# A change to a kernel

A Trainium2 kernel in Tile for eight cores. Each change is traced through the code before it is run; then its result is given, and at the end why.

## The inputs

From the reference program:

~~~python
D_MODEL = 1024
BATCH = 1
SEQ = 256
DEPTH = 2
HEAD_DIM = 64
ATTN_HEADS = 8
ATTN_WIDTH = ATTN_HEADS * HEAD_DIM
GLA_HEADS = 4
GLA_DK = 64
GLA_DV = 128
GLA_K_WIDTH = GLA_HEADS * GLA_DK
GLA_V_WIDTH = GLA_HEADS * GLA_DV
GLA_GATE_RANK = 16
GLA_TAU = 16.0
GLA_CHUNK = 64
MIX_WIDTH = ATTN_WIDTH + GLA_V_WIDTH
IN_WIDTH = 3 * ATTN_WIDTH + 2 * GLA_K_WIDTH + 2 * GLA_V_WIDTH + GLA_GATE_RANK
D_FF = -(-8 * D_MODEL // (3 * 256)) * 256
ROPE_THETA = 500000.0
ROPE_DIM = HEAD_DIM // 4
DILATED_PATTERNS = ((128, 1), (512, 4), (2048, 16))
N_PATTERNS = len(DILATED_PATTERNS)
N_KEYS = DILATED_PATTERNS[0][0] // DILATED_PATTERNS[0][1] + 1
Q_BLOCK = 128
RMS_EPS = 1e-6
kernel_name = "hymba_dilated_gla_hybrid"
F32 = jnp.float32
_drawn_inputs = setup_float32
def setup_float32(seed: int = 0) -> dict:
    key = jax.random.key(0)
    ks = jax.random.split(key, 16)
    L, D = DEPTH, D_MODEL
    def nrm(k, shape, fan_in):
        return jax.random.normal(k, shape, F32) * (fan_in ** -0.5)
    def gain(k, shape):
        return 1.0 + 0.05 * jax.random.normal(k, shape, F32)
    return {
        "x": jax.random.normal(ks[0], (BATCH, SEQ, D), F32),
        "mix_pre_norm": gain(ks[1], (L, D)),
        "mix_post_norm": gain(ks[2], (L, D)),
        "ffn_pre_norm": gain(ks[3], (L, D)),
        "ffn_post_norm": gain(ks[4], (L, D)),
        "w_in": nrm(ks[5], (L, D, IN_WIDTH), D),
        "gla_w_gate_up": nrm(ks[6], (L, GLA_GATE_RANK, GLA_K_WIDTH), GLA_GATE_RANK),
        "gla_b_gate": 0.1 * jax.random.normal(ks[7], (L, GLA_K_WIDTH), F32),
        "gla_out_norm": gain(ks[8], (L, GLA_V_WIDTH)),
        "attn_out_norm": gain(ks[9], (L, ATTN_WIDTH)),
        "w_out": nrm(ks[10], (L, MIX_WIDTH, D), MIX_WIDTH),
        "w_gate": nrm(ks[11], (L, D, D_FF), D),
        "w_up": nrm(ks[12], (L, D, D_FF), D),
        "w_down": nrm(ks[13], (L, D_FF, D), D_FF),
    }
def setup_float32(seed=0):
    import zlib
    import numpy as np
    out = dict(_drawn_inputs(seed))
    spreads = {}
    factors = {}
    for name, (base, spread) in spreads.items():
        noise = np.random.default_rng([zlib.crc32(name.encode()), seed]).standard_normal(out[name].shape)
        drawn = base * np.exp(spread * noise) if base else spread * noise
        out[name] = __import__('jax').numpy.asarray(drawn.astype(out[name].dtype))
    for name, factor in factors.items():
        out[name] = (out[name] * factor).astype(out[name].dtype)
    return out
def setup_inputs():
    return {k: jnp.asarray(v).astype(jnp.bfloat16) for k, v in setup_float32(0).items()}
~~~

## The kernel

This version passes the check below.

~~~python
import numpy as np
import ml_dtypes
import concourse.bass as bass
from concourse import mybir
A = mybir.ActivationFunctionType
O = mybir.AluOpType
BF = mybir.dt.bfloat16
F32 = mybir.dt.float32
CORES = ("core_a", "core_b", "hbm")
PAIRS = ("core_a", "core_b")
EPS = 1e-6
GROUPS = [list(range(8))]
def input_shard_spec():
    return {
        "x": (None, CORES, None),
        "gla_w_gate_up": (None, None, PAIRS),
        "gla_b_gate": (None, PAIRS),
        "gla_out_norm": (None, CORES),
        "attn_out_norm": (None, CORES),
        "w_gate": (None, None, CORES),
        "w_up": (None, None, CORES),
        "w_down": (None, CORES, None),
    }
def _decay_patterns():
    u = np.arange(128)[:, None]
    t = np.arange(128)[None, :]
    def level(half):
        mid = (t // (2 * half)) * 2 * half + half - 1
        return np.where(t > mid, (u > mid) & (u <= t), (u > t) & (u <= mid)) / 16.0
    ref = (t // 8) * 8 + 3
    base = (((u > ref) & (u <= t)).astype(float) - ((u > t) & (u <= ref))) / 16.0
    early, late = (u > t) / 16.0, (u <= t) / 16.0
    return np.concatenate(
        [early, level(8), base, -base, late, level(64), level(32), level(16), level(16)], axis=1
    )
def _block_masks():
    s = np.arange(128)[:, None]
    t = np.arange(128)[None, :]
    eight = (s // 16 == t // 16) & (s % 16 < 8) & (t % 16 >= 8)
    base = (s // 8 == t // 8) & (s <= t)
    return np.concatenate([eight, base], axis=1).astype(float)
def _rope():
    inv = 500000.0 ** (-(np.arange(8) * 2.0) / 16.0)
    ang = np.arange(256)[None, :] * inv[:, None]
    cos, sin = np.ones((64, 256)), np.zeros((64, 256))
    cos[0:8] = cos[8:16] = np.cos(ang)
    sin[0:8], sin[8:16] = np.sin(ang), -np.sin(ang)
    return np.concatenate([np.concatenate([cos / 8, cos]), np.concatenate([sin / 8, sin])], axis=1)
def _attn_mask():
    q = np.arange(256)[:, None]
    k = np.arange(256)[None, :]
    d = q - k
    mult = ((d >= 0) & (d <= 128)).astype(int) + ((d >= 0) & (d % 4 == 0)) + ((d >= 0) & (d % 16 == 0))
    m = np.where(mult > 0, np.log(np.maximum(mult, 1)), -30000.0)
    m = np.concatenate([m[0:128, 0:128], m[128:256, :]], axis=1)
    high = m.astype(ml_dtypes.bfloat16).astype(np.float64)
    return np.concatenate([high, m - high], axis=1)
def _square_consts():
    swap = np.zeros((128, 128))
    for base in (0, 64):
        for i in range(8):
            swap[base + i + 8, base + i] = 1
            swap[base + i, base + i + 8] = 1
    ones_d = np.full((128, 128), 1.0 / 1024)
    ones_h = np.zeros((128, 128))
    ones_h[0:64, 0:64] = 1.0 / 128
    ones_h[64:128, 64:128] = 1.0 / 512
    return np.concatenate([swap, ones_d, ones_h], axis=1)
def kernel(tc, ins, outs):
    nc = tc.nc
    E = mybir.EngineType
    with tc.sbuf_pool(name="const", bufs=1) as cp, tc.sbuf_pool(name="wts", bufs=1) as wp, \
            tc.sbuf_pool(name="work", bufs=2) as sp, tc.psum_pool(name="psum", bufs=7) as pp, \
            tc.psum_pool(name="pmain", bufs=1) as pm, \
            tc.manual_schedule(engines={E.PE, E.Activation, E.DVE}):
        _body(tc, ins, outs[0], cp, wp, sp, pp, pm)
def _body(tc, ins, out, cp, wp, sp, pp, pm):
    nc = tc.nc
    V, S, T, G = nc.vector, nc.scalar, nc.tensor, nc.gpsimd
    sync = mybir.DependencyInfo(mybir.DependencyClass.Sync, mybir.DependencyReason.DATA)
    LNEXP, SILU = "natural_log_exp_and_others", "silu_and_others"
    act = S.activation
    bf = lambda a: np.ascontiguousarray(a).astype(ml_dtypes.bfloat16)
    d_sq = nc.inline_tensor(bf(_square_consts()), name="c_sq")
    d_dec = nc.inline_tensor(bf(_decay_patterns()), name="c_dec")
    d_msk = nc.inline_tensor(bf(_block_masks()), name="c_msk")
    d_rope = nc.inline_tensor(bf(_rope()), name="c_rope")
    d_att = nc.inline_tensor(bf(_attn_mask()), name="c_att")
    def ps(cols=512, name="ps", dt=F32):
        return pp.tile([128, cols], dt, name=name, tag="ps")
    pid = nc.sync.partition_id()
    x_rows = cp.tile([32, 1024], BF, name="x_rows")
    S.dma_start(out=x_rows[:], in_=ins["x"][0, :, :])
    grow = [cp.tile([16, 128], BF, name="grow0"), cp.tile([50, 128], BF, name="grow1")]
    norm_rows = lambda n: ins[n].rearrange("l (k p) -> (l k) p", p=128)
    S.dma_start(out=grow[0][:], in_=norm_rows("mix_pre_norm"))
    sq_c = cp.tile([128, 384], BF, name="sq_c")
    S.dma_start(out=sq_c[:], in_=d_sq[:])
    swap, ones_d, ones_h = (sq_c[:, 128 * i:128 * i + 128] for i in range(3))
    ident = cp.tile([128, 128], BF, name="ident")
    G.memset(ident[:], 1.0)
    G.affine_select(ident[:], ident[:], [[1, 128]], O.is_equal, 0.0, base=0, channel_multiplier=-1)
    ident = ident[:]
    S.preload_act_table_set(LNEXP)
    dec = cp.tile([128, 1152], BF, name="dec")
    msk = cp.tile([128, 2, 128], BF, name="msk")
    rope = cp.tile([128, 2, 256], BF, name="rope")
    att = cp.tile([128, 2, 384], BF, name="att")
    w_in, w_g, w_u, w_d, w_o, w_gu = [], [], [], [], [], []
    def dma(after, **kw):
        i = nc.sync.dma_start(**kw)
        if after is not None:
            tc.add_manual_dep(i.ins, after.ins.name, sync, reason="paced load")
    def load_w_in(l, after):
        w = wp.tile([128, 8, 8, 64], BF, name=f"w_in{l}")
        src = ins["w_in"][l].rearrange("(k p) c -> p k c", p=128)
        gu = cp.tile([81, 64], BF, name=f"w_gu{l}")
        own = pid * 64
        pair = (pid // 2) * 64
        dma(after, out=w[:, :, 5, 0:16], in_=src[:, :, 3072:3088])
        dma(after, out=w[:, :, 4, :], in_=src[:, :, bass.ds(own + 2560, 64)])
        w_in.append(w[:].rearrange("p k a c -> p k (a c)"))
        w_gu.append(gu)
        cols = {0: own, 1: own + 512, 6: pair + 1536, 7: pair + 1792, 2: own + 1024, 3: own + 2048}
        def rest(after, which):
            for c in which:
                dma(after, out=w[:, :, c, :], in_=src[:, :, bass.ds(cols[c], 64)])
                if c == 0:
                    dma(after, out=gu[64:80, :], in_=ins["gla_w_gate_up"][l])
                    dma(after, out=gu[80:81, :], in_=ins["gla_b_gate"][l:l + 1, :])
        return rest
    def load_w_out(l, after, first):
        if first:
            w_o.append(wp.tile([128, 8, 1024], BF, name=f"w_out{l}"))
        r = 0 if first else 4
        for half, base in ((0, 512), (1, 0)):
            dma(after, out=w_o[l][64 * half:64 * half + 64, r:r + 4],
                in_=ins["w_out"][l, base + 64 * r:base + 64 * r + 256, :].rearrange("(r p) d -> p r d", p=64))
    def load_ffn_in(l, after, to, name):
        t = wp.tile([128, 8, 352], BF, name=f"{name}{l}")
        dma(after, out=t[:], in_=ins[name][l].rearrange("(k p) c -> p k c", p=128))
        to.append(t)
    def load_ffn_down(l, after):
        wd = wp.tile([128, 3, 1024], BF, name=f"w_d{l}")
        dma(after, out=wd[:, 0:2, :], in_=ins["w_down"][l, 0:256, :].rearrange("(f p) d -> p f d", p=128))
        dma(after, out=wd[0:96, 2, :], in_=ins["w_down"][l, 256:352, :])
        w_d.append(wd)
    rest_w_in = load_w_in(0, None)
    def load_constants(after):
        rest_w_in(after, (0, 1, 6, 7))
        dma(after, out=rope[:], in_=d_rope[:].rearrange("p (a t) -> p a t", a=2))
        dma(after, out=dec[:], in_=d_dec[:])
        rest_w_in(after, (2, 3))
        dma(after, out=att[:], in_=d_att[:].rearrange("p (a t) -> p a t", a=2))
        dma(after, out=msk[:], in_=d_msk[:].rearrange("p (a t) -> p a t", a=2))
        for i, n in enumerate(("mix_post_norm", "ffn_pre_norm", "ffn_post_norm")):
            dma(after, out=grow[1][16 * i:16 * i + 16, :], in_=norm_rows(n))
        dma(after, out=grow[1][48:50, 0:64], in_=ins["gla_out_norm"][:, :])
        dma(after, out=grow[1][48:50, 64:128], in_=ins["attn_out_norm"][:, :])
    eps = cp.tile([128, 1], F32, name="eps")
    V.memset(eps[:], EPS)
    gscale = cp.tile([128, 1], F32, name="gscale")
    V.memset(gscale[0:64], 0.125)
    V.memset(gscale[64:128], 1.0)
    glow = cp.tile([96, 256], BF, name="glow")
    V.memset(glow[64:96], 1.0)
    warm = cp.tile([128, 640], BF, name="warm")
    V.memset(warm[:], 0.0)
    psm = pm.tile([128, 3, 128], F32, name="psm")
    V.memset(psm[:], 0.0)
    pay = cp.tile([128, 8, 64], BF, name="pay")
    def keep_warm(n, rhs=None):
        junk = ps(512, "junk")
        for _ in range(n):
            r = warm[:, 128:640] if rhs is None else rhs
            T.matmul(junk[:, 0:r.free_size()], warm[:, 0:128], r, start=True, stop=True)
    one = cp.tile([1, 1], F32, name="one")
    V.memset(one[:], 1.0)
    rsx = cp.tile([128, 256], F32, name="rsx")
    G.memset(rsx[64:128], 1.0)
    gains = cp.tile([128, 66], F32, name="gains")
    gg = cp.tile([128, 24], F32, name="gg")
    h = cp.tile([128, 8, 32], F32, name="h")
    px = ps(256, "px", BF)
    for k in range(8):
        T.transpose(px[:, 32 * k:32 * k + 32], x_rows[:, 128 * k:128 * k + 128], ident[0:32, 0:32])
    pg = ps(128, "pg", BF)
    T.transpose(pg[:, 0:16], grow[0][:], ident[0:16, 0:16])
    V.tensor_copy(gains[:, 0:16], pg[:, 0:16])
    def transpose_gains():
        pg = ps(128, "pg", BF)
        T.transpose(pg[:, 0:50], grow[1][:], ident[0:50, 0:50])
        V.tensor_copy(gains[:, 16:66], pg[:, 0:50])
        V.tensor_tensor(gg[:, 0:16], gains[:, 16:32], gains[:, 32:48], O.mult)
        V.tensor_tensor(gg[:, 16:24], gains[:, 48:56], gains[:, 8:16], O.mult)
    def bc(g, lo=0, n=8):
        return g[:, lo:lo + n].unsqueeze(2).to_broadcast([128, n, 32])
    def gain(kind, l, lo=0, n=8):
        return bc(gains, kind * 16 + l * 8 + lo, n)
    def over(rs, n=8):
        return rs[:].unsqueeze(1).to_broadcast([128, n, 32])
    rs_made = []
    def rstd(squares):
        pn = ps(32, "pn")
        for i, (sq, n) in enumerate(squares):
            for k in range(n):
                T.matmul(pn[:], ones_d, sq[:, k, :], start=i == 0 and k == 0,
                         stop=i == len(squares) - 1 and k == n - 1)
        lg = sp.tile([128, 32], F32, name="lg")
        act(lg[:], pn[:], A.Ln, bias=eps[:])
        rs = sp.tile([128, 32], F32, name="rs")
        rs_made.append(act(rs[:], lg[:], A.Exp, scale=-0.5))
        return rs
    def exchange(parts, name, shape, **kw):
        got = [sp.tile(s, p.dtype, name=f"{name}{i}") for i, (p, s) in enumerate(zip(parts, shape))]
        with tc.collective(replica_groups=GROUPS, shared_outs=[g[:] for g in got], sems=len(parts)) as cc:
            incs = []
            for g, p, sem in zip(got, parts, cc.sems):
                incs.append(cc.remote_dma_broadcast_einops(g[:], p[:], remote_sem=sem, **kw))
            for g, sem, inc in zip(got, cc.sems, incs):
                cc.wait_inc(sem, inc, acquire=[g[:]])
        return got
    GATHER = dict(repeat="R p f -> S p R f")
    def gather(parts, squares, early, loads, rs=None):
        ag = [sp.tile([128, 8, 64], BF, name=f"ag{i}") for i in range(4)]
        rsf = sp.tile([128, 8, 32], F32, name="rsf")
        with tc.collective(replica_groups=GROUPS, shared_outs=[a[:] for a in ag] + [rsf[:]], sems=5) as cc:
            for i in range(4):
                inc = cc.remote_dma_broadcast_einops(ag[i][:], parts[i][:], remote_sem=cc.sems[i], **GATHER)
                cc.wait_inc(cc.sems[i], inc, acquire=[ag[i][:]])
            early(ag)
            rs = rstd(squares) if rs is None else rs
            loads(rs_made[-1])
            inc = cc.remote_dma_broadcast_einops(rsf[:], rs[:], remote_sem=cc.sems[4], **GATHER)
            cc.wait_inc(cc.sems[4], inc, acquire=[rsf[:]])
        return ag, rsf[:].rearrange("p r t -> p (r t)")
    def chunk(ag, k):
        return ag[k // 2][:, :, 32 * (k % 2):32 * (k % 2) + 32]
    def proj(out_, w, lo, n, ag, ks=range(8)):
        for k in ks:
            m = T.matmul(out_, w[:, k, lo:lo + n], chunk(ag, k), start=k == 0, stop=k == 7)
        return m
    parts = []
    for i in range(4):
        hn = sp.tile([128, 64], BF, name=f"hn{i}")
        m = V.tensor_tensor(hn[:].rearrange("p (k t) -> p k t", k=2),
                            px[:, 64 * i:64 * i + 64].rearrange("p (k t) -> p k t", k=2), gain(0, 0, 2 * i, 2), O.mult)
        parts.append(hn)
    load_constants(m)
    sq = sp.tile([128, 8, 32], BF, name="sq")
    act(sq[:].rearrange("p k t -> p (k t)"), px[:], A.Square)
    V.tensor_copy(h[:], px[:].rearrange("p (k t) -> p k t", k=8))
    rs0 = rstd([(sq, 8)])
    squares = None
    def post_norm(half, kind, l, both, hg, keep, each=2, dt=BF, update=True):
        pw, mg, own, squares = [], [], [], []
        for i in range(2):
            p = half(i)
            pw.append(p)
            sq = sp.tile([128, 4, 32], BF, name=f"sqh{i}")
            act(sq[:], p, A.Square)
            squares.append((sq, 4))
            g = sp.tile([128, 4, 32], dt, name=f"mg{i}")
            V.tensor_tensor(g[:], p, bc(both, 4 * i, 4), O.mult)
            mg.append(g)
        if update:
            for i in range(2):
                g = sp.tile([128, 4, 32], F32, name=f"m1{i}")
                V.tensor_tensor(g[:], pw[i], gain(kind, l, 4 * i, 4), O.mult)
                own.append(g)
        rs = rstd(squares)
        keep_warm(keep)
        parts = []
        for i in range(0, 8, each):
            a, b = i // 4, i % 4
            t = sp.tile([128, each, 32], mg[0].dtype, name=f"t{i}")
            V.tensor_tensor(t[:], mg[a][:, b:b + each], over(rs, each), O.mult)
            hn = sp.tile([128, 32 * each], BF, name=f"hn{i // each}")
            V.tensor_tensor(hn[:].rearrange("p (k t) -> p k t", k=each), t[:], hg[:, i:i + each], O.add)
            parts.append(hn)
        new = []
        def finish():
            for i in range(2):
                g = own[i]
                V.tensor_tensor(g[:], g[:], over(rs, 4), O.mult)
                V.tensor_tensor(h[:, 4 * i:4 * i + 4], h[:, 4 * i:4 * i + 4], g[:], O.add)
                sq = sp.tile([128, 4, 32], BF, name=f"sqn{i}")
                act(sq[:], h[:, 4 * i:4 * i + 4], A.Square)
                new.append((sq, 4))
        return parts, new, finish
    for l in range(2):
        w = w_in[l]
        psc, pd, pqk = ps(384, "psc"), ps(256, "pd"), ps(256, "pqk")
        def early(ag):
            keep_warm(5)
            for i in range(2 if l else 0):
                T.matmul(psc[:], ident, att[:, i, :], start=i == 0, stop=False, skip_group_check=True)
            proj(pd[0:80, :], w, 256, 80, ag, range(4))
        def loads(m):
            load_w_out(l, m, True)
            load_w_out(l, m, False)
            if l:
                load_ffn_in(l, m, w_g, "w_gate")
        ag, rsf = gather(parts, squares, early, loads, None if l else rs0)
        proj(pqk[:], w, 0, 128, ag, range(4))
        proj(pd[0:80, :], w, 256, 80, ag, range(4, 8))
        proj(pqk[:], w, 0, 128, ag, range(4, 8))
        G.tensor_copy(rsx[0:64], rsf[0:64])
        V.tensor_tensor(glow[64:80, :], pd[64:80, :], rsf[64:80], O.mult)
        t1 = sp.tile([128, 256], BF, name="t1")
        V.tensor_tensor(t1[:], pqk[:], rope[:, 0, :], O.mult)
        t2 = sp.tile([128, 256], BF, name="t2")
        V.tensor_tensor(t2[:], pqk[:], rope[:, 1, :], O.mult)
        pz = ps(128, "pz")
        for j in range(2):
            T.matmul(pz[:, 64 * j:64 * j + 64], glow[64:81, 128 * j:128 * j + 128], w_gu[l][64:81, :],
                     start=True, stop=True)
        ab = sp.tile([128, 128], F32, name="ab")
        act(ab[:], pz[:], A.Abs)
        act(ab[:], ab[:], A.Exp, scale=-1.0)
        act(ab[:], ab[:], A.Ln, bias=1.0)
        gr = sp.tile([64, 256], F32, name="gr")
        V.tensor_tensor(gr[:], pd[0:64, :], rsf[0:64], O.mult)
        gc = sp.tile([64, 256], F32, name="gc")
        zc = sp.tile([128, 128], F32, name="zc")
        V.tensor_scalar(zc[:], pz[:], -160.0, 0.0, O.max, O.min)
        prc = ps(2, "prc")
        for j in range(2):
            T.matmul(prc[:, j:j + 1], rsf[0:1, 128 * j:128 * j + 128], one[:], start=True, stop=True)
        vsc = sp.tile([128, 2, 2], F32, name="vsc")
        pgk = ps(256, "pgk")
        proj(pgk[:], w, 384, 128, ag)
        prq = ps(512, "prq")
        def rope_half(c):
            T.matmul(prq[0:64, 256 * c:256 * c + 256], ident[:, 64 * c:64 * c + 64], t1[:], start=True, stop=False)
            T.matmul(prq[0:64, 256 * c:256 * c + 256], swap[:, 64 * c:64 * c + 64], t2[:], start=False, stop=True)
        rope_half(0)
        la = sp.tile([128, 2, 64], BF, name="la")
        V.tensor_tensor(la[:].rearrange("p j k -> p (j k)"), zc[:], ab[:], O.subtract)
        V.tensor_scalar(gc[:], gr[:], -80.0, None, O.max)
        gqk = sp.tile([128, 2, 256], BF, name="gqk")
        act(gqk[:, 0], pgk[:], A.Copy, scale=gscale[:])
        with tc.high_priority():
            G.tensor_copy(gqk[0:64, 1], gqk[64:128, 0])
            G.tensor_copy(gqk[64:128, 1], gqk[0:64, 0])
        act(vsc[:, :, 0], prc[:], A.Copy)
        act(vsc[:, :, 1], prc[:], A.Square)
        ex = sp.tile([128, 2, 4, 128], BF, name="ex")
        pe = [ps(512, "pe0"), ps(512, "pe1")]
        for j in range(2):
            if j == 0:
                T.matmul(pe[j][0:64, :], la[:, j, :], dec[:, 0:512], start=True, stop=True)
            else:
                T.matmul(pe[j][0:64, 0:128], la[:, j, :], dec[:, 512:640], start=True, stop=True)
                T.matmul(pe[j][0:64, 128:512], la[:, j, :], dec[:, 128:512], start=True, stop=True)
            T.matmul(pe[j][64:128, :], la[:, j, :], dec[:, 640:1152], start=True, stop=True)
            act(ex[:, j].rearrange("p s t -> p (s t)"), pe[j][:], A.Exp)
            if j == 0:
                rope_half(1)
        if l == 0:
            for i in range(2):
                T.matmul(psc[:], ident, att[:, i, :], start=i == 0, stop=False, skip_group_check=True)
            transpose_gains()
        pv = ps(256, "pv")
        proj(pv[:], w, 128, 128, ag, range(4))
        x0 = sp.tile([128, 2, 3, 128], BF, name="x0")
        x1 = sp.tile([128, 2, 3, 128], BF, name="x1")
        def decayed(j):
            t = slice(128 * j, 128 * j + 128)
            V.tensor_tensor(x0[:, j], ex[:, j, 0:3], gqk[:, 0, t].unsqueeze(1).to_broadcast([128, 3, 128]), O.mult)
            V.tensor_tensor(x1[:, j, 0:2], ex[:, j, 0:2], gqk[:, 1, t].unsqueeze(1).to_broadcast([128, 2, 128]), O.mult)
            V.tensor_tensor(x1[:, j, 2], ex[:, j, 3], gqk[:, 1, t], O.mult)
        qk_t = sp.tile([64, 2, 256], BF, name="qk_t")
        V.tensor_tensor(qk_t[:], prq[0:64, :].rearrange("p (c t) -> p c t", c=2),
                        rsf[0:64].unsqueeze(1).to_broadcast([64, 2, 256]), O.mult)
        q_t, k_t = qk_t[:, 0], qk_t[:, 1]
        decayed(0)
        T.matmul(psc[:, 0:128], q_t[:, 0:128], k_t[:, 0:128], start=False, stop=False, skip_group_check=True)
        T.matmul(psc[:, 128:384], q_t[:, 128:256], k_t[:], start=False, stop=True, skip_group_check=True)
        proj(pv[:], w, 128, 128, ag, range(4, 8))
        sig = sp.tile([64, 256], F32, name="sig")
        act(sig[:], gc[:], A.Exp, scale=-1.0)
        act(sig[:], sig[:], A.Ln, bias=1.0)
        vt = sp.tile([128, 256], BF, name="vt")
        act(vt[:], pv[:], A.Copy)
        act(sig[:], sig[:], A.Exp, scale=-1.0)
        mx = sp.tile([128, 2], F32, name="mx")
        V.reduce_max(mx[:, 0:1], psc[:, 0:128], axis=mybir.AxisListType.X, negate=True)
        V.reduce_max(mx[:, 1:2], psc[:, 128:384], axis=mybir.AxisListType.X, negate=True)
        decayed(1)
        keep_warm(2)
        vv = sp.tile([128, 2, 128], BF, name="vv")
        pvt = ps(256, "pvt", BF)
        for j in range(2):
            T.transpose(pvt[:, 128 * j:128 * j + 128], vt[:, 128 * j:128 * j + 128], ident)
        p8 = ps(512, "p8")
        prob = sp.tile([128, 384], BF, name="prob")
        sm = sp.tile([128, 2], F32, name="sm")
        act(prob[:, 0:128], psc[:, 0:128], A.Exp, bias=mx[:, 0:1], accum_out=sm[:, 0:1])
        act(prob[:, 128:384], psc[:, 128:384], A.Exp, bias=mx[:, 1:2], accum_out=sm[:, 1:2])
        rc = sp.tile([128, 2], F32, name="rc")
        V.reciprocal(rc[:], sm[:])
        dg = sp.tile([128, 2, 128], BF, name="dg")
        for i in range(2):
            V.tensor_scalar(dg[:, i], ident, rc[:, i:i + 1], None, O.mult)
        V.tensor_tensor(vv[:].rearrange("p j (a c) -> p j a c", a=2), pvt[:].rearrange("p (j a c) -> p j a c", j=2, a=2),
                        vsc[:].unsqueeze(3).to_broadcast([128, 2, 2, 64]), O.mult)
        am = sp.tile([128, 3, 128], BF, name="am")
        for j in range(2):
            for slot, half in ((0, 64), (1, 32), (2, 16)):
                for a in range(0, 128, 2 * half):
                    T.matmul(psm[a:a + half, j, a + half:a + 2 * half], x0[64:128, j, slot, a:a + half],
                             x1[64:128, j, slot, a + half:a + 2 * half], start=True, stop=True)
            if j:
                T.matmul(psm[:, 2, :], x1[0:64, 0, 0], x0[0:64, 1, 0], start=True, stop=True)
            for s in (1, 2):
                T.matmul(p8[:, 256 * j + 128 * s - 128:256 * j + 128 * s], x1[0:64, j, s], x0[0:64, j, s],
                         start=True, stop=True)
        pt = ps(384, "pt")
        T.matmul(pt[:, 0:128], prob[:, 0:128], dg[:, 0], start=True, stop=True)
        T.matmul(pt[:, 128:256], prob[:, 128:256], dg[:, 1], start=True, stop=True)
        T.matmul(pt[:, 256:384], prob[:, 256:384], dg[:, 1], start=True, stop=True)
        p_t = sp.tile([128, 384], BF, name="p_t")
        act(am[:], psm[:], A.Copy)
        act(p_t[:], pt[:], A.Copy)
        keep_warm(2)
        a8 = sp.tile([128, 2, 2, 128], BF, name="a8")
        for j in range(2):
            V.tensor_tensor(a8[:, j], p8[:, 256 * j:256 * j + 256].rearrange("p (a t) -> p a t", a=2), msk[:], O.mult)
        G.tensor_scalar(gr[:], gr[:], gains[0:64, 64 + l:65 + l], None, O.mult)
        G.tensor_tensor(pay[0:64, :, 32:64], gr[:].rearrange("p (r t) -> p r t", r=8),
                        sig[:].rearrange("p (r t) -> p r t", r=8), O.mult)
        G.tensor_copy(pay[64:128, :, 32:64],
                      gains[64:128, 64 + l:65 + l].unsqueeze(1).to_broadcast([64, 8, 32]))
        for j in range(2):
            po = ps(128, f"po{j}")
            gv = vv[:, j, 64:128]
            T.matmul(po[0:64, :], gv, am[:, j], start=True, stop=False)
            if j == 1:
                T.matmul(po[0:64, :], vv[:, 0, 64:128], am[:, 2], start=False, stop=False)
            for a in range(2):
                T.matmul(po[0:64, :], gv, a8[:, j, a], start=False, stop=a == 1)
            T.matmul(po[64:128, :], vv[:, 0, 0:64], p_t[:, 128 * j:128 * j + 128], start=True, stop=j == 0)
            if j == 1:
                T.matmul(po[64:128, :], vv[:, 1, 0:64], p_t[:, 256:384], start=False, stop=True)
            m = V.tensor_tensor(pay[:, 4 * j:4 * j + 4, 0:32], po[:].rearrange("p (r t) -> p r t", r=4),
                            rsx[:, 128 * j:128 * j + 128].rearrange("p (r t) -> p r t", r=4), O.mult)
        keep_warm(4)
        if l == 0:
            load_ffn_in(l, m, w_g, "w_gate")
        load_ffn_in(l, m, w_u, "w_up")
        if l:
            load_ffn_down(l, m)
        got, = exchange([pay], "got", [[128, 8, 64]], rearrange="R p S f -> S p R f")
        o_sq = sp.tile([128, 8, 32], BF, name="o_sq")
        V.tensor_tensor(o_sq[:], got[:, :, 0:32], got[:, :, 0:32], O.mult)
        og = sp.tile([128, 4, 2, 32], BF, name="og")
        V.tensor_tensor(og[:].rearrange("p a b t -> p (a b) t"), got[:, :, 0:32], got[:, :, 32:64], O.mult)
        hg = sp.tile([128, 8, 32], BF, name="hg")
        V.tensor_tensor(hg[:], h[:], gain(2, l), O.mult)
        pn = ps(128, "pnh")
        for b in range(2):
            T.matmul(pn[0:64, :].rearrange("p (a t) -> p a t", a=4), ones_h[:, 0:64],
                     o_sq[:].rearrange("p (a b) t -> p a b t", b=2)[:, :, b, :], start=b == 0, stop=b == 1)
        for r in range(8):
            T.matmul(pn[64:128, :].rearrange("p (a t) -> p a t", a=4), ones_h[:, 64:128],
                     o_sq[:, r, :].unsqueeze(1).to_broadcast([128, 4, 32]), start=r == 0, stop=r == 7)
        rh = sp.tile([128, 4, 32], F32, name="rh")
        act(rh[:].rearrange("p a t -> p (a t)"), pn[:], A.Ln, bias=eps[:])
        act(rh[:], rh[:], A.Exp, scale=-0.5)
        mixed = sp.tile([128, 4, 2, 32], BF, name="mixed")
        V.tensor_tensor(mixed[:], og[:], rh[:].unsqueeze(2).to_broadcast([128, 4, 2, 32]), O.mult)
        keep_warm(3)
        def w_out_half(i):
            p = ps(128, f"pw{i}")
            for d in range(4):
                c = 128 * (4 * i + d)
                for r in range(8):
                    T.matmul(p[:, 32 * d:32 * d + 32], w_o[l][:, r, c:c + 128], mixed[:, r // 2, r % 2, :],
                             start=r == 0, stop=r == 7)
            return p[:].rearrange("p (k t) -> p k t", k=4)
        parts, squares, finish = post_norm(w_out_half, 1, l, gg[:, 8 * l:8 * l + 8], hg, keep=4)
        state = {}
        def early(ag):
            keep_warm(5, parts[1][:])
            state["g"], state["u"] = ps(256, "pgt"), ps(256, "pup")
            proj(state["g"][:], w_g[l], 0, 128, ag, range(4))
        finish()
        def loads(m):
            if l == 0:
                load_ffn_down(l, m)
                state["rest"] = load_w_in(1, m)
                state["rest"](m, (0, 1, 6, 7))
        ag, rsf = gather(parts, squares, early, loads)
        S.preload_act_table_set(SILU)
        hid = sp.tile([128, 3, 256], BF, name="hid")
        for f, n in ((0, 128), (1, 128), (2, 96)):
            if f == 0:
                pgt, pup = state["g"], state["u"]
                proj(pup[0:n, :], w_u[l], 0, n, ag, range(4))
                proj(pgt[0:n, :], w_g[l], 0, n, ag, range(4, 8))
                proj(pup[0:n, :], w_u[l], 0, n, ag, range(4, 8))
            else:
                pgt, pup = ps(256, "pgt"), ps(256, "pup")
                proj(pgt[0:n, :], w_g[l], 128 * f, n, ag)
                proj(pup[0:n, :], w_u[l], 128 * f, n, ag)
            gt = sp.tile([128, 256], F32, name="gt")
            V.tensor_tensor(gt[0:n], pgt[0:n, :], rsf[0:n], O.mult)
            si = sp.tile([128, 256], F32, name="si")
            act(si[0:n], gt[0:n], A.Silu)
            up = sp.tile([128, 256], F32, name="up")
            V.tensor_tensor(up[0:n], pup[0:n, :], rsf[0:n], O.mult)
            V.tensor_tensor(hid[0:n, f, :], up[0:n], si[0:n], O.mult)
        S.preload_act_table_set(LNEXP)
        hg = sp.tile([128, 8, 32], BF, name="hg")
        if l == 0:
            V.tensor_tensor(hg[:], h[:], gain(0, 1), O.mult)
        parts = [sp.tile([128, 8, 2, 32], BF, name=f"pay2{q}") for q in range(4)]
        pdn = [ps(256, f"pdn{d}") for d in range(4)]
        def down(d, fs):
            for f in fs:
                n = 96 if f == 2 else 128
                T.matmul(pdn[d][:], w_d[l][0:n, f, 128 * d:128 * d + 128], hid[0:n, f, :], start=f == 0, stop=f == 2)
        for d in range(4):
            down(d, (0, 1))
        for d in range(8):
            if d < 4:
                down(d, (2,))
            else:
                pdn.append(ps(256, f"pdn{d}"))
                down(d, (0, 1, 2))
            src = pdn[d][:].rearrange("p (r t) -> p r t", r=8)
            if d % 2:
                act(parts[d // 2][:, :, 1, :], src, A.Copy)
            else:
                V.tensor_copy(parts[d // 2][:, :, 0, :], src)
        parts = [p[:].rearrange("p r k t -> p r (k t)") for p in parts]
        part = exchange(parts, "part", [[128, 8, 64]] * 4, rearrange="R p S f -> S p R f")
        keep_warm(3)
        def sum_half(i):
            pf = ps(128, f"pf{i}")
            for q in range(2):
                for r in range(8):
                    m = T.matmul(pf[:, 64 * q:64 * q + 64], ident, part[2 * i + q][:, r, :], start=r == 0, stop=r == 7)
            if l == 0 and i == 0:
                state["rest"](m, (2, 3))
            return pf[:].rearrange("p (k t) -> p k t", k=4)
        if l == 0:
            parts, squares, finish = post_norm(sum_half, 3, l, gg[:, 16:24], hg, keep=4)
            finish()
        else:
            parts, _, _ = post_norm(sum_half, 3, l, gains[:, 56:64], h, keep=4, each=4, dt=F32, update=False)
    rows = cp.tile([128, 256], BF, name="rows")
    for i in range(2):
        po = ps(256, f"pout{i}", BF)
        for k in range(4):
            p = 64 * i + 32 * (k // 2)
            T.matmul(po[p:p + 32, 128 * (k % 2):128 * (k % 2) + 128], parts[i][:, 32 * k:32 * k + 32], ident,
                     is_transpose=True, start=True, stop=True)
        V.tensor_copy(rows[64 * i:64 * i + 64, :], po[64 * i:64 * i + 64, :])
    fin = cp.tile([128, 8, 256], BF, name="fin")
    halves = [slice(64 * i, 64 * i + 64) for i in range(2)]
    with tc.collective(replica_groups=GROUPS, shared_outs=[fin[p] for p in halves], sems=2) as cc:
        for p, sem in zip(halves, cc.sems):
            inc = cc.remote_dma_broadcast_einops(fin[p], rows[p], remote_sem=sem, **GATHER)
            cc.wait_inc(sem, inc, acquire=[fin[p]])
    dst = out[0].rearrange("(r p) (g d) -> g p r d", p=32, g=4)
    for g in range(4):
        (nc.sync, nc.scalar)[g % 2].dma_start(out=dst[g], in_=fin[32 * g:32 * g + 32])
~~~

## The check

Each version is built for the chip and then run in the instruction-level simulator with its race detector on. The run must end, and the outputs must be finite and agree with the reference within bounds. A version can fail by a data race, a semaphore race, a deadlock, NaN or inf, wrong values, a read of memory that it has not written, or a refusal by the build. The simulator fills memory that was never written with NaN and refuses most reads of bytes that still belong to an earlier tile. Tile gives a tile its slot at its first write; tiles of one tag take their slots in the order in which the code first writes them, while other ready work may be reordered; a deadlock over slots is found when the kernel is built.

## Change 1, to the kernel above

~~~diff
--- before.py
+++ after.py
@@ -88,9 +88,9 @@
     d_att = nc.inline_tensor(bf(_attn_mask()), name="c_att")
     def ps(cols=512, name="ps", dt=F32):
         return pp.tile([128, cols], dt, name=name, tag="ps")
+    x_rows = cp.tile([32, 1024], BF, name="x_rows")
+    nc.sync.dma_start(out=x_rows[:], in_=ins["x"][0, :, :])
     pid = nc.sync.partition_id()
-    x_rows = cp.tile([32, 1024], BF, name="x_rows")
-    S.dma_start(out=x_rows[:], in_=ins["x"][0, :, :])
     grow = [cp.tile([16, 128], BF, name="grow0"), cp.tile([50, 128], BF, name="grow1")]
     norm_rows = lambda n: ins[n].rearrange("l (k p) -> (l k) p", p=128)
     S.dma_start(out=grow[0][:], in_=norm_rows("mix_pre_norm"))
@@ -147,8 +147,9 @@
         w_d.append(wd)
     rest_w_in = load_w_in(0, None)
     def load_constants(after):
-        rest_w_in(after, (0, 1, 6, 7))
+        rest_w_in(after, (0, 1))
         dma(after, out=rope[:], in_=d_rope[:].rearrange("p (a t) -> p a t", a=2))
+        rest_w_in(after, (6, 7))
         dma(after, out=dec[:], in_=d_dec[:])
         rest_w_in(after, (2, 3))
         dma(after, out=att[:], in_=d_att[:].rearrange("p (a t) -> p a t", a=2))
@@ -170,6 +171,8 @@
     V.memset(psm[:], 0.0)
     pay = cp.tile([128, 8, 64], BF, name="pay")
     def keep_warm(n, rhs=None):
+        if n == 0:
+            return
         junk = ps(512, "junk")
         for _ in range(n):
             r = warm[:, 128:640] if rhs is None else rhs
@@ -186,7 +189,7 @@
         T.transpose(px[:, 32 * k:32 * k + 32], x_rows[:, 128 * k:128 * k + 128], ident[0:32, 0:32])
     pg = ps(128, "pg", BF)
     T.transpose(pg[:, 0:16], grow[0][:], ident[0:16, 0:16])
-    V.tensor_copy(gains[:, 0:16], pg[:, 0:16])
+    first_gains = V.tensor_copy(gains[:, 0:16], pg[:, 0:16])
     def transpose_gains():
         pg = ps(128, "pg", BF)
         T.transpose(pg[:, 0:50], grow[1][:], ident[0:50, 0:50])
@@ -243,10 +246,10 @@
     parts = []
     for i in range(4):
         hn = sp.tile([128, 64], BF, name=f"hn{i}")
-        m = V.tensor_tensor(hn[:].rearrange("p (k t) -> p k t", k=2),
-                            px[:, 64 * i:64 * i + 64].rearrange("p (k t) -> p k t", k=2), gain(0, 0, 2 * i, 2), O.mult)
+        V.tensor_tensor(hn[:].rearrange("p (k t) -> p k t", k=2),
+                        px[:, 64 * i:64 * i + 64].rearrange("p (k t) -> p k t", k=2), gain(0, 0, 2 * i, 2), O.mult)
         parts.append(hn)
-    load_constants(m)
+    load_constants(first_gains)
     sq = sp.tile([128, 8, 32], BF, name="sq")
     act(sq[:].rearrange("p k t -> p (k t)"), px[:], A.Square)
     V.tensor_copy(h[:], px[:].rearrange("p (k t) -> p k t", k=8))
@@ -292,25 +295,33 @@
         w = w_in[l]
         psc, pd, pqk = ps(384, "psc"), ps(256, "pd"), ps(256, "pqk")
         def early(ag):
-            keep_warm(5)
+            keep_warm(5 if l else 1)
             for i in range(2 if l else 0):
                 T.matmul(psc[:], ident, att[:, i, :], start=i == 0, stop=False, skip_group_check=True)
-            proj(pd[0:80, :], w, 256, 80, ag, range(4))
+            proj(pd[0:80, :], w, 256, 80, ag, range(4 if l else 8))
+            keep_warm(0 if l else 2)
         def loads(m):
+            if l:
+                load_w_out(l, m, True)
+                load_w_out(l, m, False)
+                load_ffn_in(l, m, w_g, "w_gate")
+        ag, rsf = gather(parts, squares, early, loads, None if l else rs0)
+        if l:
+            proj(pqk[:], w, 0, 128, ag, range(4))
+            proj(pd[0:80, :], w, 256, 80, ag, range(4, 8))
+            proj(pqk[:], w, 0, 128, ag, range(4, 8))
+        G.tensor_copy(rsx[0:64], rsf[0:64])
+        m = V.tensor_tensor(glow[64:80, :], pd[64:80, :], rsf[64:80], O.mult)
+        if l == 0:
             load_w_out(l, m, True)
             load_w_out(l, m, False)
-            if l:
-                load_ffn_in(l, m, w_g, "w_gate")
-        ag, rsf = gather(parts, squares, early, loads, None if l else rs0)
-        proj(pqk[:], w, 0, 128, ag, range(4))
-        proj(pd[0:80, :], w, 256, 80, ag, range(4, 8))
-        proj(pqk[:], w, 0, 128, ag, range(4, 8))
-        G.tensor_copy(rsx[0:64], rsf[0:64])
-        V.tensor_tensor(glow[64:80, :], pd[64:80, :], rsf[64:80], O.mult)
         t1 = sp.tile([128, 256], BF, name="t1")
-        V.tensor_tensor(t1[:], pqk[:], rope[:, 0, :], O.mult)
         t2 = sp.tile([128, 256], BF, name="t2")
-        V.tensor_tensor(t2[:], pqk[:], rope[:, 1, :], O.mult)
+        def rotate():
+            V.tensor_tensor(t1[:], pqk[:], rope[:, 0, :], O.mult)
+            V.tensor_tensor(t2[:], pqk[:], rope[:, 1, :], O.mult)
+        if l:
+            rotate()
         pz = ps(128, "pz")
         for j in range(2):
             T.matmul(pz[:, 64 * j:64 * j + 64], glow[64:81, 128 * j:128 * j + 128], w_gu[l][64:81, :],
@@ -322,29 +333,32 @@
         gr = sp.tile([64, 256], F32, name="gr")
         V.tensor_tensor(gr[:], pd[0:64, :], rsf[0:64], O.mult)
         gc = sp.tile([64, 256], F32, name="gc")
+        V.tensor_scalar(gc[:], gr[:], -80.0, None, O.max)
+        sig = sp.tile([64, 256], F32, name="sig")
+        act(sig[:], gc[:], A.Exp, scale=-1.0)
         zc = sp.tile([128, 128], F32, name="zc")
         V.tensor_scalar(zc[:], pz[:], -160.0, 0.0, O.max, O.min)
-        prc = ps(2, "prc")
-        for j in range(2):
-            T.matmul(prc[:, j:j + 1], rsf[0:1, 128 * j:128 * j + 128], one[:], start=True, stop=True)
-        vsc = sp.tile([128, 2, 2], F32, name="vsc")
+        if l == 0:
+            keep_warm(2)
+            proj(pqk[:], w, 0, 128, ag)
+            keep_warm(2)
         pgk = ps(256, "pgk")
         proj(pgk[:], w, 384, 128, ag)
         prq = ps(512, "prq")
         def rope_half(c):
             T.matmul(prq[0:64, 256 * c:256 * c + 256], ident[:, 64 * c:64 * c + 64], t1[:], start=True, stop=False)
             T.matmul(prq[0:64, 256 * c:256 * c + 256], swap[:, 64 * c:64 * c + 64], t2[:], start=False, stop=True)
-        rope_half(0)
         la = sp.tile([128, 2, 64], BF, name="la")
         V.tensor_tensor(la[:].rearrange("p j k -> p (j k)"), zc[:], ab[:], O.subtract)
-        V.tensor_scalar(gc[:], gr[:], -80.0, None, O.max)
+        if l == 0:
+            rotate()
+        rope_half(0)
         gqk = sp.tile([128, 2, 256], BF, name="gqk")
         act(gqk[:, 0], pgk[:], A.Copy, scale=gscale[:])
         with tc.high_priority():
             G.tensor_copy(gqk[0:64, 1], gqk[64:128, 0])
             G.tensor_copy(gqk[64:128, 1], gqk[0:64, 0])
-        act(vsc[:, :, 0], prc[:], A.Copy)
-        act(vsc[:, :, 1], prc[:], A.Square)
+        act(sig[:], sig[:], A.Ln, bias=1.0)
         ex = sp.tile([128, 2, 4, 128], BF, name="ex")
         pe = [ps(512, "pe0"), ps(512, "pe1")]
         for j in range(2):
@@ -357,10 +371,7 @@
             act(ex[:, j].rearrange("p s t -> p (s t)"), pe[j][:], A.Exp)
             if j == 0:
                 rope_half(1)
-        if l == 0:
-            for i in range(2):
-                T.matmul(psc[:], ident, att[:, i, :], start=i == 0, stop=False, skip_group_check=True)
-            transpose_gains()
+        act(sig[:], sig[:], A.Exp, scale=-1.0)
         pv = ps(256, "pv")
         proj(pv[:], w, 128, 128, ag, range(4))
         x0 = sp.tile([128, 2, 3, 128], BF, name="x0")
@@ -375,38 +386,21 @@
                         rsf[0:64].unsqueeze(1).to_broadcast([64, 2, 256]), O.mult)
         q_t, k_t = qk_t[:, 0], qk_t[:, 1]
         decayed(0)
+        if l == 0:
+            for i in range(2):
+                T.matmul(psc[:], ident, att[:, i, :], start=i == 0, stop=False, skip_group_check=True)
         T.matmul(psc[:, 0:128], q_t[:, 0:128], k_t[:, 0:128], start=False, stop=False, skip_group_check=True)
         T.matmul(psc[:, 128:384], q_t[:, 128:256], k_t[:], start=False, stop=True, skip_group_check=True)
-        proj(pv[:], w, 128, 128, ag, range(4, 8))
-        sig = sp.tile([64, 256], F32, name="sig")
-        act(sig[:], gc[:], A.Exp, scale=-1.0)
-        act(sig[:], sig[:], A.Ln, bias=1.0)
-        vt = sp.tile([128, 256], BF, name="vt")
-        act(vt[:], pv[:], A.Copy)
-        act(sig[:], sig[:], A.Exp, scale=-1.0)
         mx = sp.tile([128, 2], F32, name="mx")
-        V.reduce_max(mx[:, 0:1], psc[:, 0:128], axis=mybir.AxisListType.X, negate=True)
-        V.reduce_max(mx[:, 1:2], psc[:, 128:384], axis=mybir.AxisListType.X, negate=True)
-        decayed(1)
-        keep_warm(2)
-        vv = sp.tile([128, 2, 128], BF, name="vv")
-        pvt = ps(256, "pvt", BF)
-        for j in range(2):
-            T.transpose(pvt[:, 128 * j:128 * j + 128], vt[:, 128 * j:128 * j + 128], ident)
-        p8 = ps(512, "p8")
         prob = sp.tile([128, 384], BF, name="prob")
         sm = sp.tile([128, 2], F32, name="sm")
-        act(prob[:, 0:128], psc[:, 0:128], A.Exp, bias=mx[:, 0:1], accum_out=sm[:, 0:1])
-        act(prob[:, 128:384], psc[:, 128:384], A.Exp, bias=mx[:, 1:2], accum_out=sm[:, 1:2])
-        rc = sp.tile([128, 2], F32, name="rc")
-        V.reciprocal(rc[:], sm[:])
-        dg = sp.tile([128, 2, 128], BF, name="dg")
-        for i in range(2):
-            V.tensor_scalar(dg[:, i], ident, rc[:, i:i + 1], None, O.mult)
-        V.tensor_tensor(vv[:].rearrange("p j (a c) -> p j a c", a=2), pvt[:].rearrange("p (j a c) -> p j a c", j=2, a=2),
-                        vsc[:].unsqueeze(3).to_broadcast([128, 2, 2, 64]), O.mult)
+        for c, cols in ((0, slice(0, 128)), (1, slice(128, 384))):
+            V.reduce_max(mx[:, c:c + 1], psc[:, cols], axis=mybir.AxisListType.X, negate=True)
+            act(prob[:, cols], psc[:, cols], A.Exp, bias=mx[:, c:c + 1], accum_out=sm[:, c:c + 1])
+        decayed(1)
+        p8 = ps(512, "p8")
         am = sp.tile([128, 3, 128], BF, name="am")
-        for j in range(2):
+        def gla_scores(j):
             for slot, half in ((0, 64), (1, 32), (2, 16)):
                 for a in range(0, 128, 2 * half):
                     T.matmul(psm[a:a + half, j, a + half:a + 2 * half], x0[64:128, j, slot, a:a + half],
@@ -416,6 +410,28 @@
             for s in (1, 2):
                 T.matmul(p8[:, 256 * j + 128 * s - 128:256 * j + 128 * s], x1[0:64, j, s], x0[0:64, j, s],
                          start=True, stop=True)
+        gla_scores(0)
+        proj(pv[:], w, 128, 128, ag, range(4, 8))
+        vt = sp.tile([128, 256], BF, name="vt")
+        act(vt[:], pv[:], A.Copy)
+        gla_scores(1)
+        prc = ps(2, "prc")
+        for j in range(2):
+            T.matmul(prc[:, j:j + 1], rsf[0:1, 128 * j:128 * j + 128], one[:], start=True, stop=True)
+        vsc = sp.tile([128, 2, 2], F32, name="vsc")
+        act(vsc[:, :, 0], prc[:], A.Copy)
+        act(vsc[:, :, 1], prc[:], A.Square)
+        vv = sp.tile([128, 2, 128], BF, name="vv")
+        pvt = ps(256, "pvt", BF)
+        for j in range(2):
+            T.transpose(pvt[:, 128 * j:128 * j + 128], vt[:, 128 * j:128 * j + 128], ident)
+        if l == 0:
+            transpose_gains()
+        rc = sp.tile([128, 2], F32, name="rc")
+        V.reciprocal(rc[:], sm[:])
+        dg = sp.tile([128, 2, 128], BF, name="dg")
+        for i in range(2):
+            V.tensor_scalar(dg[:, i], ident, rc[:, i:i + 1], None, O.mult)
         pt = ps(384, "pt")
         T.matmul(pt[:, 0:128], prob[:, 0:128], dg[:, 0], start=True, stop=True)
         T.matmul(pt[:, 128:256], prob[:, 128:256], dg[:, 1], start=True, stop=True)
@@ -427,6 +443,9 @@
         a8 = sp.tile([128, 2, 2, 128], BF, name="a8")
         for j in range(2):
             V.tensor_tensor(a8[:, j], p8[:, 256 * j:256 * j + 256].rearrange("p (a t) -> p a t", a=2), msk[:], O.mult)
+            if j == 0:
+                V.tensor_tensor(vv[:].rearrange("p j (a c) -> p j a c", a=2), pvt[:].rearrange("p (j a c) -> p j a c", j=2, a=2),
+                                vsc[:].unsqueeze(3).to_broadcast([128, 2, 2, 64]), O.mult)
         G.tensor_scalar(gr[:], gr[:], gains[0:64, 64 + l:65 + l], None, O.mult)
         G.tensor_tensor(pay[0:64, :, 32:64], gr[:].rearrange("p (r t) -> p r t", r=8),
                         sig[:].rearrange("p (r t) -> p r t", r=8), O.mult)
@@ -468,15 +487,17 @@
         rh = sp.tile([128, 4, 32], F32, name="rh")
         act(rh[:].rearrange("p a t -> p (a t)"), pn[:], A.Ln, bias=eps[:])
         act(rh[:], rh[:], A.Exp, scale=-0.5)
-        mixed = sp.tile([128, 4, 2, 32], BF, name="mixed")
-        V.tensor_tensor(mixed[:], og[:], rh[:].unsqueeze(2).to_broadcast([128, 4, 2, 32]), O.mult)
+        mixed = [sp.tile([128, 2, 2, 32], BF, name=f"mixed{i}") for i in range(2)]
+        for i in range(2):
+            V.tensor_tensor(mixed[i][:], og[:, 2 * i:2 * i + 2],
+                            rh[:, 2 * i:2 * i + 2].unsqueeze(2).to_broadcast([128, 2, 2, 32]), O.mult)
         keep_warm(3)
         def w_out_half(i):
             p = ps(128, f"pw{i}")
             for d in range(4):
                 c = 128 * (4 * i + d)
                 for r in range(8):
-                    T.matmul(p[:, 32 * d:32 * d + 32], w_o[l][:, r, c:c + 128], mixed[:, r // 2, r % 2, :],
+                    T.matmul(p[:, 32 * d:32 * d + 32], w_o[l][:, r, c:c + 128], mixed[r // 4][:, r % 4 // 2, r % 2, :],
                              start=r == 0, stop=r == 7)
             return p[:].rearrange("p (k t) -> p k t", k=4)
         parts, squares, finish = post_norm(w_out_half, 1, l, gg[:, 8 * l:8 * l + 8], hg, keep=4)
~~~

### Trace

1. Hunks in order.
 a. `x_rows` load moves from the ACT queue to sync, before `partition_id()`.
 b. `load_constants` loads `rope` between `w_in` columns (0, 1) and (6, 7).
 c. `keep_warm(0)` returns early.
 d. `first_gains` names the gains copy and paces `load_constants` in place of the last `hn` multiply.
 e. In layer 0, `pd` is projected whole in `early`, `pqk` after `pz`, and `rotate()` after `la`. `load_w_out` now follows the `glow` multiply.
 f. `gc` and `sig` move up; `prc`/`vsc` move down; the three `sig` activations are spread out.
 g. Layer 0 `psc` mask matmuls move behind `decayed(0)`. Maxima and exponentials alternate.
 h. The score matmuls become `gla_scores(j)`, with the second half of `pv` between the two calls. `transpose_gains`, `pvt`, `rc`, `dg` and `vv` move.
 i. `mixed` becomes two [128,2,2,32] tiles.

2. Start and pacing. Does the sync queue wait on itself? `first_gains` reads `pg`, whose transpose reads `grow[0]`, loaded by the ACT queue. On PE it follows the `px` transposes, which read `x_rows`, a sync load with no wait. The paced loads write `rope`, `dec`, `att`, `msk`, `grow[1]`, `gu` and columns of `w_in0`, none of which an earlier instruction accesses. No cycle. `c == 0` is still in (0, 1), so `gu[64:81]` is loaded for `pz`.

3. `w_o` indexing. In layer 0, `load_w_out(l, m, True)` appends `w_o[0]` before `w_out_half` reads it; layer 1 appends index 1 in `loads`. Both halves, `r` = 0 and 4, are still called. Their wait is on `glow`, which waits for the fifth collective semaphore. Can that block the `rsf` broadcast? The broadcast depends on `rs0` alone, and its wait is traced before the `glow` multiply. Neither needs `w_out`.

4. Chunks in `early`. For l = 0, `proj(pd[0:80, :], w, 256, 80, ag, range(8))` reads `ag[0..3]`. `gather` calls `early(ag)` after the loop of four `cc.wait_inc(... acquire=[ag[i][:]])`, so all four are acquired. start falls on k = 0 and stop on k = 7. For l = 1, `range(4)` and then 4..8 remain.

5. PSUM slots, layer 0. Seven slots; order of first writes: junk, pd, junk, pz, junk, pqk, junk, pgk, prq, pe0, pe1, pv, psc, p8, prc, pvt, pg, pt, junk, po0, po1. Each junk has no reader. Does PE ever wait for a release that lies behind it?
 - By pe1, the possible holders are pd, pz, pqk, pgk, prq, pe0 and pe1. `rope_half(0)` needs `t1`/`t2`, which the DVE makes after `glow`, `gr`, `gc`, `zc`, `la`, so pd, pqk and zc's read of pz have been passed; `la` needs `ab`, so pz is free. pgk is freed by the `gqk` activation, which needs only PE work already issued.
 - At pt, holders are at most psc, p8, prc, pvt, pg, pt: six. pv went with `vt`.
 - At po0 and po1: p8 is read by `a8`, pvt by `vv`, and both are ahead of the `po` multiplies on DVE.
 No wait points backward.

6. PSUM slots, layer 1. psc is written in `early`, so it stays live. At pe1: psc, pd, pqk, pz, pgk, prq, pe0 would be seven ahead of it. Before `pe[0]`, PE needs `la`, which is behind `gr`, `t1`, `t2` and `zc`. pd, pqk and pz are therefore released, leaving psc, pgk, prq, pe0, pe1. At p8: psc, pv, p8, perhaps pe1; prq was freed by `qk_t`, needed by the psc matmuls. At pt: psc, p8, prc, pvt, pt. At most five. Closed.

7. In-order engines: is there a cycle across PE, ACT and DVE in layer 0?
 - ACT: Abs, Exp, Ln on `ab`; `sig` Exp (needs `gc`, DVE before `zc`); `gqk`; `sig` Ln; ex0; ex1; `sig` Exp; prob0; prob1; vt; vsc; am; p_t.
 - DVE: glow, gr, gc, zc, la, t1, t2, qk_t, decayed(0), max0, max1, decayed(1), gains copies, rc, dg, a8[0], vv, a8[1], po.
 - PE: pz, pqk, pgk, rope 0, pe0, rope 1, pe1, pv first half, psc, scores 0, pv second half, scores 1, prc, pvt, gains transpose, pt, po.
 `qk_t` needs rope 1, issued before psc. Scores 0 needs `decayed(0)` only. vt needs the pv second half, which needs nothing of vt. `decayed(1)` waits for max1, which needs psc. Scores 1 needs `decayed(1)`. `vv` needs pvt and `vsc`, both independent of `a8`. Every edge points earlier. Acyclic.

8. psc bank shared by ACT and DVE. Now `act(prob[:, cols], psc...)` for c = 0 is traced between two `reduce_max` reads of the same bank. The Trainium skill's PSUM page says a ScalarE read together with a VectorE read on one bank and quadrant raises a collision. Can max1 run beside prob0? The kernel writes no semaphore; Tile serialises same-bank pairs of two engines within a tensor, in traced order: max0, prob0, max1, prob1. max1 waits for prob0, which waits for mx0. Slower, no collision, no cycle. The `mx` and `sm` columns are disjoint and each is written before its read.

9. psc accumulation. In layer 0 the first mask matmul has start=True on all 384 columns, the second adds, then the two score matmuls with start=False add over 0:128 and 128:384. No other start matmul touches that bank between, since other tiles have other slots. Values as before.

10. Split accumulations elsewhere. pv opens with k = 0..3, then psc, psm and p8 are written in their own banks, then k = 4..7 add. pv's bits survive because `first_mm` clears only the output's bank. prq: half 0 is stopped before half 1 starts in the same bank, and clearing bits keeps data. psm: each block is a single start/stop matmul, never accumulated; the zero regions come from the first memset. `psm[:, 2, :]` is still written once, under `if j`, after the j = 1 blocks. `act(am[:], psm[:])` follows all of it.

11. Row tiles into one bank. The skill warns about two row tiles writing one bank at once. In scores 1, psm blocks from partitions 64:128 are followed by `psm[:, 2, :]` from 0:64. Could the split bring a new pair together? The pv matmuls and `scores(1)` only add space between j = 0 and j = 1; the adjacent j = 1 pair has the same instructions in the same order as before, with the sixteens' blocks between. p8 reads rows 0:64 throughout. No new pair.

12. New reads of `sig` and `gr`. `gc` is taken from `gr` right after `gr` is written and long before `G.tensor_scalar(gr[:], gr[:], ...)`. `sig` passes Exp, Ln, Exp, and GpSimd reads it afterwards. exp(80) is finite in fp32, as the clamp intends. All these functions stay between the `LNEXP` preloads; SILU comes only in the FFN.

13. Gains. `transpose_gains()` now follows pvt. First readers of `gains[:, 16:66]`: the GpSimd scaling by `gains[0:64, 64 + l:65 + l]`, then `hg` and `gg`, all later in the code. `gains[:, 0:16]` comes from `first_gains`, before `hn`. Closed.

14. `rsf` and `ag` lifetime. `prc` reads `rsf` later, but before the `pay` exchange; the next gather takes the other of two buffers, and the following reuse is covered by `shared_outs` with tracked readers. Nothing reads `rsf` beyond the layer's mixing part.

15. `mixed`. r = 0 gives [0][:, 0, 0]; r = 3 gives [0][:, 1, 1]; r = 4 gives [1][:, 0, 0]; r = 7 gives [1][:, 1, 1]. Old index r // 2 equals 2(r // 4) + (r % 4) // 2. `og` and `rh` slices match in shape [128,2,2,32]. Total bytes are unchanged.

16. Weighing. No fault was found. The riskiest new access is prob0 reading psc beside max1; Tile's same-bank serialisation closes it. Next is slot order in layer 0, closed by a peak within seven. The forecast is a pass.

Verdict before the run: it passes the check (chance of passing: 88 in 100).

### Result

The version passed the check.

## Why change 1 passed

A near version read memory that it had not written, or went out of bounds:

~~~text
concourse.bass_interp.WorkerFailure: Worker process crashed during simulation: 1 (exit code 1), 2 (exit code 1), 3 (exit code 1), 4 (exit code 1), 5 (exit code 1), 6 (exit code 1), 7 (exit code 1), 8 (exit code 1)
Worker 1 raised RuntimeError: Attempt to read data for sbuf tensor t1_242 (id: 40) accessed memory that's uninitialized
(The other workers' errors are in this exception's `raised`, and on stderr.)
~~~

From that version to this one (the hunks that bear on the fault; 6 others are left out):

~~~diff
--- before.py
+++ after.py
@@ -348,9 +349,9 @@
             T.matmul(prq[0:64, 256 * c:256 * c + 256], ident[:, 64 * c:64 * c + 64], t1[:], start=True, stop=False)
             T.matmul(prq[0:64, 256 * c:256 * c + 256], swap[:, 64 * c:64 * c + 64], t2[:], start=False, stop=True)
-        rope_half(0)
         la = sp.tile([128, 2, 64], BF, name="la")
         V.tensor_tensor(la[:].rearrange("p j k -> p (j k)"), zc[:], ab[:], O.subtract)
         if l == 0:
             rotate()
+        rope_half(0)
         gqk = sp.tile([128, 2, 256], BF, name="gqk")
         act(gqk[:, 0], pgk[:], A.Copy, scale=gscale[:])
~~~

The easiest break was the layer 0 rotation. The change moves the writes of `t1` and `t2` into `rotate()`, and layer 0 calls it only after `la`, because `pqk` is projected late. `rope_half(0)` reads both tiles as matmul operands. In this version `if l == 0: rotate()` stands directly above `rope_half(0)`, so the write is traced before the read and Tile makes the matmul wait.

The near version called `rope_half(0)` above `la`, ahead of the layer 0 `rotate()`. Its message, `sbuf tensor t1_242` "accessed memory that's uninitialized", fits: the first reader is the `ident[:, 0:64]` matmul on `t1[:]` in layer 0. The deciding rule comes from the code and the message: a read traced before its only write has no write to depend on, and for a plain matmul operand the simulator refuses it. In layer 1 `rotate()` runs earlier, straight after `glow`. The kernel before the change wrote `t1` and `t2` unconditionally there, which protected both layers.

The other real risk is `psc`, read by ACT between two DVE maxima; same-bank serialisation in traced order closes it.

The trace in hindsight. The forecast was right. Steps 5 and 7 decide it: `t1`, `t2` precede `rope 0`. They take the `rotate()` position for granted and never quote the two adjacent calls; step 16 names `psc` as riskiest instead.

Step 11 is false at "with the sixteens' blocks between": the half = 16 blocks are themselves the row 64:128 writes, and the last one directly precedes the `psm[:, 2, :]` matmul from rows 0:64. Its finding of no new pair stands.

Step 13 is false at "First readers of `gains[:, 16:66]`: the GpSimd scaling": the `gg` multiplies inside `transpose_gains()` read it first, just after the copy.

The run settles the slot-order doubts of steps 5 to 7 for the build and simulator; row tiles on a chip stay not run.

To carry over. When a producer is moved into a helper called at different places per layer, check in each layer that its call is traced before the first reader, including readers hidden in another helper such as `rope_half`.
